# A change to a kernel

A Trainium2 kernel in raw Bass for eight cores. Each change is traced through the code before it is run; then its result is given, and at the end why.

## The inputs

From the reference program:

~~~python
D_MODEL = 1024
BATCH = 4
SEQ = 4096
DEPTH = 1
D_MIX = D_MODEL
W_A = D_MIX // 2
W_B = D_MIX - W_A
CHUNK = 128
HEADS_A = 8
DH_A = W_A // HEADS_A
SPATIAL_INIT_STD = 0.02
S5_GROUP = 16
S5_GROUPS = W_B // S5_GROUP
S5_STATE = 64
DT_MIN = 1e-3
DT_MAX = 1e-1
N_EXPERT_GROUPS = 4
EXPERTS_PER_GROUP = 8
TOP_K = 2
D_EXPERT = 256
PLE_DIM = 256
EPS = 1e-6
kernel_name = "hymba_gmlp_s5_hmoe_block"
def setup_inputs(seed: int = 0) -> dict:
    key = jax.random.key(seed)
    ks = iter(jax.random.split(key, 40))
    L, D = DEPTH, D_MODEL
    G, P, C = S5_GROUPS, S5_STATE, S5_GROUP
    NG, EPG, F = N_EXPERT_GROUPS, EXPERTS_PER_GROUP, D_EXPERT
    nrm = lambda shape, std: jax.random.normal(next(ks), shape, jnp.float32) * std
    gain = lambda shape: 1.0 + nrm(shape, 0.02)
    n_idx = jnp.arange(P, dtype=jnp.float32)
    return {
        "x": nrm((BATCH, SEQ, D), 1.0),
        "p": nrm((L, BATCH, SEQ, PLE_DIM), 1.0),
        "norm1": gain((L, D)),
        "w_in": nrm((L, D, 2 * W_A + W_B), D ** -0.5),
        "sgu_norm": gain((L, W_A)),
        "w_spatial": nrm((L, HEADS_A, CHUNK, CHUNK), SPATIAL_INIT_STD),
        "b_spatial": gain((L, HEADS_A, CHUNK)),
        "a_re": -0.5 + nrm((L, G, P), 0.01),
        "a_im": math.pi * n_idx[None, None, :] + nrm((L, G, P), 0.01),
        "log_dt": jax.random.uniform(next(ks), (L, G), jnp.float32, math.log(DT_MIN), math.log(DT_MAX)),
        "b_re": nrm((L, G, P, C), (2 * C) ** -0.5),
        "b_im": nrm((L, G, P, C), (2 * C) ** -0.5),
        "c_re": nrm((L, G, C, P), (2 * P) ** -0.5),
        "c_im": nrm((L, G, C, P), (2 * P) ** -0.5),
        "d_skip": nrm((L, W_B), 1.0),
        "w_glu": nrm((L, W_B, 2 * W_B), W_B ** -0.5),
        "b_glu": nrm((L, 2 * W_B), 0.02),
        "out_norm_a": gain((L, W_A)),
        "out_norm_b": gain((L, W_B)),
        "w_out": nrm((L, D_MIX, D), D_MIX ** -0.5),
        "norm2": gain((L, D)),
        "w_coarse": nrm((L, D, NG), D ** -0.5),
        "b_coarse": nrm((L, NG), 0.01),
        "w_fine": nrm((L, NG, D, EPG), D ** -0.5),
        "b_fine": nrm((L, NG, EPG), 0.01),
        "w_gate_e": nrm((L, NG, EPG, D, F), D ** -0.5),
        "w_up_e": nrm((L, NG, EPG, D, F), D ** -0.5),
        "w_down_e": nrm((L, NG, EPG, F, D), F ** -0.5),
        "norm3": gain((L, D)),
        "w_ple_gate": nrm((L, D, D), D ** -0.5),
        "w_ple_proj": nrm((L, PLE_DIM, D), PLE_DIM ** -0.5),
        "final_norm": gain((D,)),
    }
~~~

## The kernel

This version passes the check below. Parts that the changes do not touch are left out, as marked.

~~~python
import math
import numpy as np
import ml_dtypes
from contextlib import ExitStack
import concourse.bass as bass
import concourse.mybir as mybir
from concourse.bass_utils import run_bass_kernel_spmd
F32 = mybir.dt.float32
BF16 = mybir.dt.bfloat16
I32 = mybir.dt.int32
AF = mybir.ActivationFunctionType
ALU = mybir.AluOpType
SAME_ENG_WAIT = True
N_DMA_SEMS = 132
DMA_CLS = {"hw": (0, 12), "sw": (12, 8), "w0": (20, 8), "wl": (28, 8), "gat": (36, 8), "sct": (44, 8), "out": (52, 8), "xgat": (60, 2), "xsct": (62, 2), "xwl": (64, 2)}
# ... lines 16 to 20 left out
NB = 10
NBB = 7
NCOL = 152
NTAIL = 24
BASE = 16512
TOP = 229344
WSZ = 128 * 6144
# ... lines 28 to 30 left out
def _is_psum_key(k):
    if isinstance(k, tuple):
# ... lines 33 to 53 stand in the diff
        self.hi = hi
    def take(self, shape, dtype):
        n = 4 if dtype in (F32, I32) else 2
        for d in shape[1:]:
            n *= d
        off = self.cur
        self.cur = off + (n + 31) // 32 * 32
        assert self.cur <= self.hi, (shape, self.cur, self.hi)
        return off
class Prog:
    def __init__(self, nc):
        self.nc = nc
# ... lines 66 to 73 stand in the diff
        self.bounds = {}
        self.keep = set()
# ... lines 76 to 102 stand in the diff
        op.signal = False
        op.seq = 0
# ... lines 105 to 111 stand in the diff
            deps.update(s["pw"])
            if _is_psum_key(k):
# ... lines 114 to 127 left out
        for k in pwrites:
# ... lines 129 to 138 left out
            deps.update(s["pw"])
            deps.update(s["war"])
            s["w"].append(op.idx)
# ... lines 142 to 153 stand in the diff
            self.last[eng] = op.idx
        op.deps = deps
        self.ops.append(op)
        return op
    def barrier(self):
        deps = set(self.last.values()) | set(self.dmas_since_barrier)
        self.dmas_since_barrier = []
# ... lines 161 to 166 stand in the diff
        ops = self.ops
        def skip_same(dop, op):
            return dop.eng == op.eng and (not op.is_dma) and (dop.eng == "pe" or not SAME_ENG_WAIT)
        for op in ops:
            for d in op.deps:
                dop = ops[d]
# ... lines 173 to 187 stand in the diff
                need = {}
                for d in op.deps:
                    dop = ops[d]
                    if dop.is_dma:
                        key = ("d", dop.slot)
                        val = dop.target
                    else:
                        if skip_same(dop, op):
                            continue
                        key = ("e", dop.eng)
# ... lines 198 to 200 left out
                if op.is_dma:
                    key = ("d", op.slot)
# ... lines 203 to 205 left out
                for key, val in need.items():
                    if waited.get(key, 0) >= val:
                        continue
                    waited[key] = val
                    sem = dsem[key[1]] if key[0] == "d" else sems[key[1]]
# ... lines 211 to 214 left out
                if op.is_dma:
                    ins.then_inc(dsem[op.slot], 16)
# ... lines 217 to 228 left out
            while pos < len(st):
# ... lines 230 to 242 left out
                with eng.register(f"flag_{eng_name}_{blk}") as r:
# ... lines 244 to 249 left out
                    with eng.Else():
                        own = sum(1 for o in group if o.signal and not o.is_dma)
                        if own:
                            if seq0:
                                eng.wait_ge(sems[eng_name], seq0)
                            eng.sem_inc(sems[eng_name], own)
                        for k in sorted({o.slot for o in group if o.is_dma}):
                            if dma0.get(k, 0):
                                eng.wait_ge(dsem[k], dma0[k])
                            eng.sem_inc(dsem[k], 16 * sum(1 for o in group if o.is_dma and o.slot == k))
                waited.clear()
                waited.update(kept)
        with nc.Block() as block:
# ... lines 263 to 272 left out
            def _(e):
# ... lines 274 to 278 left out
            def _(e):
                run("sp", e)
        self.es.close()
    def _rw(self, out, ins, pw):
        reads = []
        for x in ins:
            if isinstance(x, V):
                reads.extend(x.keys)
        if pw:
# ... lines 288 to 306 stand in the diff
            kw["scale"] = self._a(scale)
        if bias is not None:
            kw["bias"] = self._a(bias)
        rw = self._rw(out, (a, scale, bias), pw)
        if accum is not None:
# ... lines 312 to 333 stand in the diff
        oap = self._a(out)
        iap = self._a(a)
# ... lines 336 to 342 stand in the diff
                                                        bounds_check=self.bounds[most], oob_is_err=False),
                 reads=list(table.keys) + list(idx.keys), writes=list(out.keys), is_dma=True, cls=cls)
    def scatter(self, table, idx, a, most, cls="sct"):
        self.add("pool", lambda e: e.indirect_dma_start(out=table.ap, out_offset=bass.IndirectOffsetOnAxis(ap=idx.ap, axis=0),
                                                        in_=a.ap, in_offset=None, bounds_check=self.bounds[most], oob_is_err=False),
                 reads=list(a.keys) + list(idx.keys), pwrites=list(table.keys), is_dma=True, cls=cls)
def pipeline(nt, stages, t0=0):
    ns = len(stages)
    for step in range(nt - t0 + ns - 1):
        for s_ in reversed(range(ns)):
            t = t0 + step - s_
# ... lines 354 to 360 stand in the diff
    din("x", [NTOK, 1024]); din("xprev", [NTOK, 1024]); din("p", [NTOK, 256])
    din("w_in", [1024, 1536]); din("w_glu", [512, 1024]); din("w_out", [1024, 1024])
# ... lines 363 to 374 left out
    yd = V(nc.dram_tensor("yd", [2 * NTOK, 1024], F32, kind="Internal").ap(), "yd")
    P.mem = Mem(BASE, TOP)
    ident = P.tile([128, 128], F32, "ident")
# ... lines 378 to 384 stand in the diff
    wts = P.tile([128, 2, 16], F32, "wts", es=es_t)
    gidx = P.tile([128, NCOL], I32, "gidx", es=es_t)
    sidx = P.tile([128, NCOL], I32, "sidx", es=es_t)
# ... lines 388 to 392 left out
    for e_ in range(NE):
        P.flags[("x", e_)] = fl[:, e_:e_ + 1]
        P.flags[("xa", e_)] = fl[:, e_:e_ + 1]
# ... lines 396 to 439 stand in the diff
            n *= d
        v = t[:, 0:n]
        if len(shape) == 3:
            return v.re("p (a b) -> p a b", a=shape[1])
        if len(shape) == 4:
            return v.re("p (a b c) -> p a b c", a=shape[1], b=shape[2])
# ... lines 446 to 456 stand in the diff
    kf = newt(); P.ts(kf, kf1, -MAGIC, ALU.add)
    LN2_HI = 0.693359375; LN2_LO = -2.12194440e-4
    r0 = newt(); P.stt(r0, kf, -LN2_HI, ldt, ALU.mult, ALU.add)
# ... lines 460 to 491 left out
    for _ in range(4):
# ... lines 493 to 505 left out
    Bbr = newt(S3); Bbi = newt(S3)
    cmul(Bbr, Bbi, kr.us(2).bc(S3), ki.us(2).bc(S3), bre, bim, S3)
    pwr = newt((128, 16, 8)); pwi = newt((128, 16, 8))
# ... lines 509 to 515 left out
    rvr = newt((128, 16, 8)); rvi = newt((128, 16, 8))
# ... lines 517 to 524 left out
    ivr = newt(); ivi = newt()
# ... lines 526 to 531 left out
    while n < NSEG:
        sh = (128, 16, n)
# ... lines 534 to 586 stand in the diff
    Xi2 = [P.tile([128, 16, NCH + 1], BF16, f"Xi{i}", es=es_a) for i in range(2)]
    xin_r = P.tile([128, 16], F32, "xin_r", es=es_a); xin_i = P.tile([128, 16], F32, "xin_i", es=es_a)
    P.add("dve", lambda e: e.memset(xin_r.ap, 0.0), writes=["xin_r"])
    P.add("dve", lambda e: e.memset(xin_i.ap, 0.0), writes=["xin_i"])
    ds2 = [P.tile([128, 8, 8, 16], BF16, f"ds_bf{i}", es=es_a) for i in range(2)]
# ... lines 592 to 608 stand in the diff
    psZ = [P.ptile([128, 512], F32, f"psZa{i}", es=es_ps) for i in range(2)]
    psA = P.ptile([128, 2, 512], F32, "psA", es=es_ps)
    psB = P.ptile([128, 2, 512], F32, "psB", es=es_ps)
# ... lines 612 to 616 left out
    def A_front(blk):
        main = blk >= 2
        src = I["x"] if main else I["xprev"]
# ... lines 620 to 653 left out
    def A_level1(blk, halves=(0, 1)):
        main = blk >= 2
        ub = Ub2[blk % 2]
        Xr = Xr2[blk % 2]; Xi = Xi2[blk % 2]
# ... lines 658 to 692 left out
    def A_out(blk, part):
        t0 = (blk % 2) * 1024
        zb = Zb2[blk % 2]; ub = Ub2[blk % 2]
        Xr = Xr2[blk % 2]; Xi = Xi2[blk % 2]
        yT = ub.re("p (ct j) c -> p ct j c", ct=4)
        if part == 0:
            for ct in range(4):
                def pY(hh, ct=ct):
                    return psZ[hh] if ct % 2 == 0 else (psAf if hh == 0 else psBf)[:, 0:512]
                ds_ = ds2[ct % 2]; yp_ = ypre2[ct % 2]
# ... lines 703 to 717 stand in the diff
            pq = psN_bank(ct % 2)
            for j in range(8):
                P.tr(pq[:, j * 128:(j + 1) * 128], y_bf[:, j, ct * 128:(ct + 1) * 128], identb)
# ... lines 721 to 754 left out
    A_out(2, 0)
    A_level1(3, halves=(1,))
# ... lines 757 to 765 stand in the diff
    Winu = Winuv[:, :, 0:512].rk("Winu"); Winv = Winuv[:, :, 512:1024].rk("Winv")
    P.dma(Winu, I["w_in"][:, 0:512].rearrange("(c p) f -> p c f", p=128), q="pool")
# ... lines 768 to 777 stand in the diff
    sgu_bc = P.tile([128, 512], F32, "sgu_bc", es=es_b)
    P.dma(sgu_bc, I["gvec"][5:6, 0:512].partition_broadcast(128).rearrange("p a n -> p (a n)"))
# ... lines 780 to 791 left out
    xsb = ring(2, [128, 1024], F32, "xsb"); xsb2 = ring(2, [128, 1024], F32, "xsc")
    hst = ring(2, [128, 1024], F32, "hst")
    xnbt = ring(2, [128, 1024], BF16, "xnbt"); xnTt = ring(2, [128, 8, 128], BF16, "xnTt")
    sqb = P.tile([128, 1024], BF16, "sqb", es=es_b)
    NS = 3
    ssb = [ring(NS, [128, 1], F32, f"ssb{j}_") for j in range(3)]
    stb = [ring(NS, [128, 1], F32, f"stb{j}_") for j in range(3)]
    srb = [ring(NS, [128, 1], F32, f"srb{j}_") for j in range(3)]
# ... lines 800 to 808 left out
    def hdr(t):
        return V(hd[t * 128:(t + 1) * 128, :], ("hd", t))
    def b_s0(t):
        P.dma(xsb[t % 2], I["x"][t * 128:(t + 1) * 128, :])
# ... lines 813 to 819 stand in the diff
        P.cp(xnTt[t % 2], psTt, eng="dve")
    def b_s2(t):
# ... lines 822 to 832 left out
        for hh in range(8):
# ... lines 834 to 846 left out
    def b_s7(t):
        cols = slice(t * 128, (t + 1) * 128)
        for hh in range(2):
            o = psD[:, hh * 512:(hh + 1) * 512]
            for kk in range(8):
                lhs = mTa[t % 2][:, kk, :] if kk < 4 else mixTb[:, kk - 4, cols]
                P.mm(o, lhs, Wout[:, kk, hh * 512:(hh + 1) * 512], kk == 0, kk == 7)
        P.tt(hst[t % 2], xsb2[t % 2], psD, ALU.add)
        P.dma(hdr(t), hst[t % 2])
# ... lines 856 to 867 stand in the diff
    cst = P.tile([128, 384], F32, "cst", es=es_n)
    P.dma(cst, I["cst"])
# ... lines 870 to 875 left out
    xfs = ringn(3, [128, 1024], F32, "xf")
# ... lines 877 to 886 left out
    def hk2(t):
        return hin[t % 4]
    def n_sg(t):
        P.dma(hin[t % 4], hdr(t))
        if t % 4 == 2 and NBB + t // 4 < NB:
            wload(NBB + t // 4)
    def n_s0(t):
# ... lines 894 to 900 stand in the diff
    def n_s2(t):
        for dc in range(8):
            P.tr(psH[t % 2][:, dc, :], xhi[t % 3][:, dc * 128:(dc + 1) * 128], identb)
# ... lines 904 to 908 left out
    def n_s3(t):
        terms = []
        for dc in range(8):
            terms += [(hiTt[t % 2][:, dc, :], wrh[:, dc, :]), (hiTt[t % 2][:, dc, :], wrl[:, dc, :]), (loTt[t % 2][:, dc, :], wrh[:, dc, :])]
        for n_, (l_, r_) in enumerate(terms):
# ... lines 914 to 920 stand in the diff
    def reduce_x(out, in_, op):
        P.add("dve", lambda e: e.tensor_reduce(out=out.ap, in_=in_.ap, axis=AXX, op=op),
              reads=list(in_.keys), writes=list(out.keys))
# ... lines 924 to 931 left out
    S4 = (128, 16, 4); S8 = (128, 16, 8)
# ... lines 933 to 990 left out
    slot = rt([128, 2, 16])
    for k, Mk in enumerate((M1, M2)):
        Mf = Mk.re("p t g e -> p t (g e)")
        P.tt(Mf, Mf, slots, ALU.mult)
        reduce_x(slot[:, k, :], Mf, ALU.add)
    ha = rt([128, 32]); P.ts(ha, slot.re("p k t -> p (k t)"), 1.0 / 128, ALU.mult, s2=-HB, op1=ALU.add)
# ... lines 997 to 1006 stand in the diff
            j = qd * 8 + jj
            P.ts(rh[:, jj, :], io152, hi_[:, j:j + 1], ALU.is_equal, s2=rowv[:, j:j + 1], op1=ALU.mult, pw=True)
# ... lines 1009 to 1012 left out
    row = rt([128, NCOL]); P.stt(row, psIdx[:, 0:NCOL], -1.0, emp, ALU.add, ALU.add)
    P.cp(sidx, row, eng="act")
    P.ts(emp, row, float(NTOK) - 0.5, ALU.is_gt, s2=-float(NTOK), op1=ALU.mult)
    P.tt(gidx, row, emp, ALU.add)
    P.barrier()
# ... lines 1018 to 1021 left out
    stg = ringm(3, [128, 2048], F32, "stg")
# ... lines 1023 to 1059 left out
        for hh in range(2):
# ... lines 1061 to 1066 left out
        P.blk = blk
        for c, col in enumerate(cols):
            P.gather(half(xgX, c), xnd, gidx[:, col:col + 1], NTOK - 1, cls=cls)
        P.blk = None
    def extra(cols, blk, k, scls):
        P.blk = blk
# ... lines 1073 to 1078 left out
        P.blk = None
# ... lines 1080 to 1094 left out
        e_, j = pieces[n]
        src = I["wall"][e_ * WSZ:(e_ + 1) * WSZ].rearrange("(p n) -> p n", p=128)[:, j * 2048:(j + 1) * 2048]
# ... lines 1097 to 1105 left out
    for _ in range(3):
# ... lines 1107 to 1131 left out
        for lag, fn_ in ((0, m_w), (5, m_g), (6, lambda e_: cast_point(3 * e_)), (6, m_d), (6, lambda e_: cast_point(3 * e_ + 1)), (3, m_t), (4, m_u), (6, lambda e_: cast_point(3 * e_ + 2))):
            if 0 <= st_ - lag < NE:
                fn_(st_ - lag)
    P.blk = "tail"
# ... lines 1136 to 1144 left out
    def tload(i):
        k = i % 2
        def fn(e):
            with e.register(f"tl{i}") as r:
# ... lines 1149 to 1152 left out
                got = e.get_value_cache().lookup(v * 4)
# ... lines 1154 to 1161 left out
        P.blk = "tail"
    P.blk = None
    P.keep = set()
    P.barrier()
    es_ps.close()
# ... lines 1167 to 1172 stand in the diff
        return [P.tile(shape, dt, f"{name}{i}", es=es_3) for i in range(n)]
    pst = ring3(3, [128, 256], F32, "ptst"); pbf = ring3(2, [128, 256], BF16, "pbf")
    xh3 = ring3(2, [128, 1024], BF16, "xh3"); x3T = ring3(2, [128, 8, 128], BF16, "x3T")
# ... lines 1176 to 1178 left out
    NS3 = 3
    ss3 = [ring3(NS3, [128, 1], F32, f"ss3{j}_") for j in range(2)]
    st3 = [ring3(NS3, [128, 1], F32, f"st3{j}_") for j in range(2)]
    sr3 = [ring3(NS3, [128, 1], F32, f"sr3{j}_") for j in range(2)]
# ... lines 1183 to 1187 left out
    def hk_(t):
        return hrow[t % NH]
# ... lines 1190 to 1195 left out
    def c_s0(t):
        for k in range(2):
            P.stt(hk_(t), ygs[k][t % 2], wts[:, k, t:t + 1], hk_(t), ALU.mult, ALU.add)
# ... lines 1199 to 1205 stand in the diff
        for kk in range(2):
            P.tr(pslot(t)[:, kk, :], pbf[t % 2][:, kk * 128:(kk + 1) * 128], identb)
# ... lines 1208 to 1214 left out
        for hh in range(2):
# ... lines 1216 to 1226 left out
        P.actf(sq3, hk_(t), AF.Square, accum=ss3[1][t % NS3])
# ... lines 1228 to 1232 left out
    P.barrier()
    es_ps.close()
    P.emit(final_wait_keys=["OUT"])
# ... lines 1236 to 1243 left out
    hm = np.zeros((128, 2), np.float32); hm[:64, 0] = 1; hm[64:, 1] = 1
# ... lines 1245 to 1305 left out
~~~

## The check

Each version is built for the chip and then run in the instruction-level simulator with its race detector on. The run must end, and the outputs must be finite and agree with the reference within bounds. A version can fail by a data race, a semaphore race, a deadlock, NaN or inf, wrong values, a read of memory that it has not written, or a refusal by the build. The simulator fills memory that was never written with NaN and refuses most reads of bytes that still belong to an earlier tile. The race detector takes semaphore waits and drains, with what follows from them, as order. Queue order serves between TensorE's matmuls and transposes, except in the row-tile case below; on another engine it does not order a compute instruction's write after an earlier compute instruction's read, whatever the distance. It also counts as data races, when nothing orders them, two engines on one PSUM bank and 32-partition quadrant, reads included; two matmuls from different row tiles of one tiling mode into one bank and quadrant; and two Pool instructions in which different Q7 cores both read or both write the same 16 partitions, the cores being counted from each operand's start partition. A wait on an engine's compute instruction covers its earlier compute instructions. Most reads of SBUF or PSUM bytes last written under another tensor's name are refused, padding included.

## Change 1, to the kernel above

~~~diff
--- before.py
+++ after.py
@@ -33,21 +33,31 @@
         k = k[0]
     return isinstance(k, str) and k.startswith("ps")
 class Op:
-    __slots__ = ("eng", "fn", "deps", "signal", "seq", "is_dma", "slot", "target", "idx", "blk")
+    __slots__ = ("eng", "fn", "deps", "signal", "seq", "is_dma", "slot", "target", "idx", "blk", "seg", "cls", "cost", "grp", "size")
+KEYT = {}
 class V:
-    def __init__(self, ap, keys):
+    def __init__(self, ap, keys, t=None):
         self.ap = ap
         self.keys = tuple(keys) if isinstance(keys, (list, tuple)) else (keys,)
+        self.t = t
     def __getitem__(self, idx):
-        return V(self.ap[idx], self.keys)
+        return V(self.ap[idx], self.keys, self.t)
     def rk(self, *keys):
-        return V(self.ap, keys)
+        if self.t is not None:
+            for k in keys:
+                assert KEYT.setdefault(k, self.t) == self.t, k
+        return V(self.ap, keys, self.t)
     def re(self, pattern, **kw):
-        return V(self.ap.rearrange(pattern, **kw), self.keys)
+        return V(self.ap.rearrange(pattern, **kw), self.keys, self.t)
     def bc(self, shape):
-        return V(self.ap.broadcast_to(list(shape)), self.keys)
+        return V(self.ap.broadcast_to(list(shape)), self.keys, self.t)
     def us(self, d):
-        return V(self.ap.unsqueeze(d), self.keys)
+        return V(self.ap.unsqueeze(d), self.keys, self.t)
+def _n(x):
+    n = 1
+    for d in x.ap.shape[1:]:
+        n *= d
+    return n
 class Mem:
     def __init__(self, lo, hi):
         self.cur = lo
@@ -66,8 +76,12 @@
         self.ops = []
         self.es = ExitStack()
         self.st = {}
-        self.dma_uses = [0] * N_DMA_SEMS
-        self.cls_n = {}
+        self.tiles = []
+        self.seg = 0
+        self.sched = set()
+        self.pbank = 0
+        self.grp = 0
+        self.mmg = 0
         self.mem = None
         self.blk = None
         self.flags = {}
@@ -76,27 +90,56 @@
         self.uid = 0
         self.last = {}
         self.dmas_since_barrier = []
-    def tile(self, shape, dtype, key=None, es=None):
+    def claim(self, key, lo, hi):
+        t = len(self.tiles)
+        inherit = set()
+        for old in self.tiles:
+            if old["lo"] < hi and lo < old["hi"]:
+                inherit |= old["ops"]
+                old["live"] = False
+        self.tiles.append({"lo": lo, "hi": hi, "ops": set(), "inherit": inherit, "live": True, "key": key})
+        assert key not in KEYT, key
+        KEYT[key] = t
+        return t
+    def tile(self, shape, dtype, key=None, es=None, track=True):
         self.uid += 1
         name = f"t{self.uid}"
-        t = self.nc.alloc_sbuf_tensor_at(name, list(shape), dtype, offset=(es or self.mem).take(shape, dtype))
-        return V(t[:], key or name)
+        off = (es or self.mem).take(shape, dtype)
+        n = 4 if dtype in (F32, I32) else 2
+        for d in shape[1:]:
+            n *= d
+        t = self.nc.alloc_sbuf_tensor_at(name, list(shape), dtype, offset=off)
+        key = key or name
+        return V(t[:], key, self.claim(key, off, off + n) if track else None)
     def ptile(self, shape, dtype, key=None, es=None):
         self.uid += 1
         name = f"p{self.uid}"
-        t = (es or self.es).enter_context(self.nc.psum_tensor(name, list(shape), dtype))
-        return V(t[:], key or name)
+        n = 4 if dtype in (F32, I32) else 2
+        for d in shape[1:]:
+            n *= d
+        es = es or self.es
+        t = es.enter_context(self.nc.psum_tensor(name, list(shape), dtype))
+        at = self.pbank
+        self.pbank += (n + 2047) // 2048
+        def back():
+            self.pbank = at
+        es.callback(back)
+        key = key or name
+        lo = (1 << 24) + at * 2048
+        return V(t[:], key, self.claim(key, lo, lo + (n + 2047) // 2048 * 2048))
     def _s(self, k):
         s = self.st.get(k)
         if s is None:
             s = self.st[k] = {"w": [], "r": [], "war": [], "pw": [], "pr": [], "blk": None}
+            if k in KEYT:
+                s["war"] = list(self.tiles[KEYT[k]]["inherit"])
         if self.blk != s["blk"]:
             if self.blk is not None:
                 s["pw"] = list(set(s["pw"] + s["w"]))
                 s["pr"] = list(set(s["pr"] + s["r"] + s["war"]))
             s["blk"] = self.blk
         return s
-    def add(self, eng, fn, reads=(), writes=(), pwrites=(), is_dma=False, extra_deps=(), cls=None):
+    def add(self, eng, fn, reads=(), writes=(), pwrites=(), is_dma=False, extra_deps=(), cls=None, cost=None, grp=None, size=0):
         op = Op()
         op.eng = eng
         op.fn = fn
@@ -105,7 +148,19 @@
         op.is_dma = is_dma
         op.idx = len(self.ops)
         op.blk = self.blk
+        op.seg = self.seg
+        op.cost = cost if cost is not None else {"pe": 100, "act": 500, "dve": 200, "pool": 500, "sp": 300}[eng]
+        op.size = size
+        if grp is None:
+            self.grp += 1
+            grp = self.grp
+        op.grp = grp
         deps = set(extra_deps)
+        for k in tuple(reads) + tuple(writes) + tuple(pwrites):
+            if k in KEYT:
+                tl = self.tiles[KEYT[k]]
+                assert tl["live"], k
+                tl["ops"].add(op.idx)
         for k in reads:
             s = self._s(k)
             deps.update(s["w"])
@@ -142,12 +197,7 @@
         deps.discard(op.idx)
         if is_dma:
             cls = cls or ("sw" if eng == "pool" else "hw")
-            base, cnt = DMA_CLS[cls]
-            k = self.cls_n.get(cls, 0)
-            self.cls_n[cls] = k + 1
-            op.slot = base + k % cnt
-            self.dma_uses[op.slot] += 1
-            op.target = 16 * self.dma_uses[op.slot]
+            op.cls = cls
             if cls != "w0":
                 self.dmas_since_barrier.append(op.idx)
         elif fn is not None:
@@ -161,6 +211,87 @@
         for e in ("pe", "act", "dve", "pool", "sp"):
             self.add(e, None, extra_deps=deps)
         self.st = {k: v for k, v in self.st.items() if k in self.keep}
+        for tl in self.tiles:
+            tl["ops"] = set()
+            tl["inherit"] = set()
+        self.seg += 1
+    def arrange(self, ops):
+        own = {op.idx: op for op in ops}
+        units = {}
+        for op in ops:
+            units.setdefault((op.eng, op.grp), []).append(op)
+        uid = {}
+        ulist = []
+        for u in units.values():
+            for op in u:
+                uid[op.idx] = len(ulist)
+            ulist.append(u)
+        nu = len(ulist)
+        preds = [set() for _ in range(nu)]
+        succs = [set() for _ in range(nu)]
+        for op in ops:
+            for d in op.deps:
+                if d in own and uid[d] != uid[op.idx]:
+                    preds[uid[op.idx]].add(uid[d])
+                    succs[uid[d]].add(uid[op.idx])
+        cost = [sum(op.cost for op in u) for u in ulist]
+        eng = [u[0].eng for u in ulist]
+        dma = [u[0].is_dma for u in ulist]
+        full = [cost[i] + (2000 + ulist[i][0].size // 250 if dma[i] else 0) for i in range(nu)]
+        order = sorted(range(nu), key=lambda i: ulist[i][0].idx)
+        tail = [0] * nu
+        left = [len(x) for x in succs]
+        stack = [i for i in range(nu) if left[i] == 0]
+        while stack:
+            i = stack.pop()
+            tail[i] = full[i] + max([tail[j] + (60 if eng[j] == eng[i] else 180) for j in succs[i]], default=0)
+            for p in preds[i]:
+                left[p] -= 1
+                if left[p] == 0:
+                    stack.append(p)
+        wait = [len(x) for x in preds]
+        est = [0] * nu
+        avail = {}
+        for i in order:
+            if wait[i] == 0:
+                avail.setdefault(eng[i], []).append(i)
+        free = {}
+        dma_free = 0
+        out = []
+        done = 0
+        while done < nu:
+            best = None
+            for e, lst in avail.items():
+                if not lst:
+                    continue
+                f = free.get(e, 0)
+                t = max(f, min(est[i] for i in lst))
+                if best is None or t < best[0]:
+                    best = (t, e)
+            t, e = best
+            lst = avail[e]
+            pick = max((i for i in lst if est[i] <= t + 40), key=lambda i: (tail[i], -ulist[i][0].idx))
+            lst.remove(pick)
+            start = max(t, est[pick])
+            free[e] = start + cost[pick]
+            end = free[e]
+            if dma[pick]:
+                sz = ulist[pick][0].size
+                b = max(end, dma_free)
+                dma_free = b + sz // 300
+                end = dma_free + 2000
+            out.append((start, done, pick))
+            done += 1
+            for j in succs[pick]:
+                lag = 0 if eng[j] == "pe" and e == "pe" else (60 if eng[j] == e and not dma[pick] else 180)
+                est[j] = max(est[j], end + lag)
+                wait[j] -= 1
+                if wait[j] == 0:
+                    avail.setdefault(eng[j], []).append(j)
+        streams = {}
+        for _, _, i in out:
+            streams.setdefault(eng[i], []).extend(ulist[i])
+        return streams
     def emit(self, final_wait_keys=()):
         nc = self.nc
         self.add("sp", None, reads=final_wait_keys)
@@ -173,15 +304,35 @@
                 if dop.is_dma or skip_same(dop, op):
                     continue
                 dop.signal = True
-        cnt = {}
-        for op in ops:
-            if op.signal and not op.is_dma:
-                cnt[op.eng] = cnt.get(op.eng, 0) + 1
-                op.seq = cnt[op.eng]
         engs = ["pe", "act", "dve", "pool", "sp"]
+        streams = {e: [] for e in engs}
+        for seg in range(self.seg + 1):
+            part = [op for op in ops if op.seg == seg]
+            got = {e: [op for op in part if op.eng == e] for e in engs}
+            if seg in self.sched:
+                head = [op for op in part if op.fn is None]
+                got = self.arrange([op for op in part if op.fn is not None])
+                for e in engs:
+                    got[e] = got.get(e, []) + [op for op in head if op.eng == e]
+            for e in engs:
+                streams[e].extend(got[e])
+        cls_n = {}
+        dma_uses = [0] * N_DMA_SEMS
+        for e in engs:
+            n = 0
+            for op in streams[e]:
+                if op.is_dma:
+                    base, c = DMA_CLS[op.cls]
+                    k = cls_n.get(op.cls, 0)
+                    cls_n[op.cls] = k + 1
+                    op.slot = base + k % c
+                    dma_uses[op.slot] += 1
+                    op.target = 16 * dma_uses[op.slot]
+                elif op.signal:
+                    n += 1
+                    op.seq = n
         sems = {e: self.es.enter_context(nc.semaphore(f"sem_{e}")) for e in engs}
         dsem = [self.es.enter_context(nc.semaphore(f"dsem{i}")) for i in range(N_DMA_SEMS)]
-        streams = {e: [op for op in ops if op.eng == e] for e in engs}
         def run(eng_name, eng):
             waited = {}
             def one(op):
@@ -288,19 +439,26 @@
             return dict(reads=reads, pwrites=list(out.keys))
         return dict(reads=reads, writes=list(out.keys))
     @staticmethod
+    def _c(eng, n, k):
+        if eng == "dve":
+            return int(65 + max(110, k * n))
+        if eng == "act":
+            return int(210 + 0.83 * n)
+        return int(150 + 2.0 * n) if n > 1 else 450
+    @staticmethod
     def _a(x):
         return x.ap if isinstance(x, V) else x
     def tt(self, out, a, b, op, eng="dve", pw=False):
-        self.add(eng, lambda e: e.tensor_tensor(out=out.ap, in0=a.ap, in1=b.ap, op=op), **self._rw(out, (a, b), pw))
+        self.add(eng, lambda e: e.tensor_tensor(out=out.ap, in0=a.ap, in1=b.ap, op=op), cost=self._c(eng, _n(out), 1.14), **self._rw(out, (a, b), pw))
     def ts(self, out, a, s1, op0, s2=None, op1=None, eng="dve", pw=False):
         kw = {}
         if op1 is not None:
             kw["op1"] = op1
         self.add(eng, lambda e: e.tensor_scalar(out=out.ap, in0=a.ap, scalar1=self._a(s1), scalar2=self._a(s2), op0=op0, **kw),
-                 **self._rw(out, (a, s1, s2), pw))
+                 cost=self._c(eng, _n(out), 0.6) if eng == "dve" else 250, **self._rw(out, (a, s1, s2), pw))
     def stt(self, out, a, s, b, op0, op1, pw=False):
         self.add("dve", lambda e: e.scalar_tensor_tensor(out=out.ap, in0=a.ap, scalar=self._a(s), in1=b.ap, op0=op0, op1=op1),
-                 **self._rw(out, (a, s, b), pw))
+                 cost=self._c("dve", _n(out), 1.2), **self._rw(out, (a, s, b), pw))
     def actf(self, out, a, func, scale=None, bias=None, accum=None, pw=False):
         kw = {}
         if scale is not None:
@@ -312,22 +470,25 @@
             kw["accum_out"] = accum.ap
             rw.setdefault("writes", [])
             rw["writes"] = list(rw["writes"]) + list(accum.keys)
-        self.add("act", lambda e: e.activation(out=out.ap, in_=a.ap, func=func, **kw), **rw)
+        self.add("act", lambda e: e.activation(out=out.ap, in_=a.ap, func=func, **kw), cost=self._c("act", _n(out), 1) + (190 if accum is not None else 0), **rw)
     def cp(self, out, a, eng="dve", pw=False):
         if eng == "act":
-            self.add("act", lambda e: e.copy(out=out.ap, in_=a.ap), **self._rw(out, (a,), pw))
+            self.add("act", lambda e: e.copy(out=out.ap, in_=a.ap), cost=self._c("act", _n(out), 1), **self._rw(out, (a,), pw))
         else:
-            self.add(eng, lambda e: e.tensor_copy(out=out.ap, in_=a.ap), **self._rw(out, (a,), pw))
+            self.add(eng, lambda e: e.tensor_copy(out=out.ap, in_=a.ap), cost=self._c(eng, _n(out), 0.8), **self._rw(out, (a,), pw))
     def mm(self, out, lhsT, rhs, start, stop):
+        if start:
+            self.grp += 1
+            self.mmg = self.grp
         self.add("pe", lambda e: e.matmul(out.ap, lhsT=lhsT.ap, rhs=rhs.ap, start=start, stop=stop),
-                 reads=list(lhsT.keys) + list(rhs.keys), pwrites=list(out.keys))
+                 reads=list(lhsT.keys) + list(rhs.keys), pwrites=list(out.keys), grp=self.mmg, cost=30 + int(0.42 * _n(rhs)))
     def tr(self, out, a, ident):
         self.add("pe", lambda e: e.transpose(out=out.ap, in_=a.ap, identity=ident.ap),
-                 reads=list(a.keys) + list(ident.keys), pwrites=list(out.keys))
+                 reads=list(a.keys) + list(ident.keys), pwrites=list(out.keys), cost=85)
     def scan(self, out, d0, d1, init):
         self.add("dve", lambda e: e.tensor_tensor_scan(out=out.ap, data0=d0.ap, data1=d1.ap, initial=self._a(init),
                                                         op0=ALU.mult, op1=ALU.add),
-                 **self._rw(out, (d0, d1, init), True))
+                 cost=int(65 + 4.1 * _n(out)), **self._rw(out, (d0, d1, init), True))
     def recip(self, out, a):
         self.add("dve", lambda e: e.reciprocal(out=out.ap, in_=a.ap), **self._rw(out, (a,), False))
     def dma(self, out, a, q="sp", pw=False, cls=None, **kw):
@@ -336,7 +497,10 @@
         rd = list(a.keys) if isinstance(a, V) else []
         wk = list(out.keys) if isinstance(out, V) else ["OUT"]
         which = dict(pwrites=wk) if (pw or not isinstance(out, V)) else dict(writes=wk)
-        self.add(q, lambda e: e.dma_start(out=oap, in_=iap, **kw), reads=rd, is_dma=True, cls=cls, **which)
+        size = 4
+        for d in oap.shape:
+            size *= d
+        self.add(q, lambda e: e.dma_start(out=oap, in_=iap, **kw), reads=rd, is_dma=True, cls=cls, size=size, cost=(1000 if q == "pool" else 400), **which)
     def gather(self, out, table, idx, most, cls="gat"):
         self.add("pool", lambda e: e.indirect_dma_start(out=out.ap, out_offset=None, in_=table.ap,
                                                         in_offset=bass.IndirectOffsetOnAxis(ap=idx.ap, axis=0),
@@ -354,7 +518,9 @@
             if t0 <= t < nt:
                 stages[s_](t)
 def build_program(nc):
+    KEYT.clear()
     P = Prog(nc)
+    P.sched = {0, 2}
     I = {}
     def din(name, shape, dt=F32):
         I[name] = nc.dram_tensor(name, list(shape), dt, kind="ExternalInput").ap()
@@ -378,7 +544,8 @@
     identb = P.tile([128, 128], BF16, "identb")
     P.dma(ident, I["ident"])
     P.cp(identb, ident)
-    gbc = P.tile([128, 1024], F32, "gbc")
+    GOFF = P.mem.cur
+    gbc = [P.tile([128, 1024], F32, "gbc")]
     mixTb = P.tile([128, 4, NTOK], BF16, "mixTb", es=Mem(TOP - 16384, TOP))
     HLO = P.mem.cur + 32
     es_t = Mem(HLO, TOP)
@@ -396,44 +563,44 @@
     P.flags["tail"] = tfl
     wrf = P.tile([128, 8, 36], F32, "wrf", es=es_t)
     HEND = es_t.cur
-    def load_gain(row, n=1024, col0=0):
-        P.dma(gbc[:, 0:n], I["gvec"][row:row + 1, col0:col0 + n].partition_broadcast(128).rearrange("p a n -> p (a n)"))
+    def load_gain(row):
+        gbc[0] = P.tile([128, 1024], F32, f"gbc_{row}", es=Mem(GOFF, TOP))
+        P.dma(gbc[0], I["gvec"][row:row + 1, :].partition_broadcast(128).rearrange("p a n -> p (a n)"))
     nhalf = P.tile([128, 1], F32, "nhalf")
     P.add("dve", lambda e: e.memset(nhalf.ap, -0.5), writes=["nhalf"])
     def rstd_from_ss(ss, n, tmp, out):
         P.ts(tmp, ss, 1.0 / n, ALU.mult, s2=EPS, op1=ALU.add, eng="pool")
         P.tt(out, tmp, nhalf, ALU.pow, eng="pool")
-    def norm_tm(src, dst_bf, scratch, ss, tmp, rstd, lo_bf=None, xf=None):
-        P.actf(scratch, src, AF.Square, accum=ss)
-        rstd_from_ss(ss, 1024, tmp, rstd)
-        if lo_bf is None:
-            P.stt(dst_bf, src, rstd, gbc, ALU.mult, ALU.mult)
-        else:
-            P.stt(xf, src, rstd, gbc, ALU.mult, ALU.mult)
-            P.cp(dst_bf, xf, eng="act")
-            P.tt(lo_bf, xf, dst_bf, ALU.subtract)
-    es_a = Mem(HLO, TOP - 16384)
+    es_a = Mem(HEND, TOP - 16384)
     sm = lambda shape, key=None, dt=F32: P.tile(shape, dt, key, es=es_a)
     NSEG = 64
     NCH = 128
     rho = P.tile([128, 16], F32, "rho", es=es_a)
     Rr = P.tile([128, 16, NSEG], F32, "Rr", es=es_a); Ri = P.tile([128, 16, NSEG], F32, "Ri", es=es_a)
-    QTp = P.tile([128, 32, 2, 128], BF16, "QTp", es=es_a)
+    QT = P.tile([128, 16, 2, 128], BF16, "QT", es=es_a)
     MT = P.tile([128, 32, 128], BF16, "MT", es=es_a)
     PT = P.tile([128, 16, 2, 128], BF16, "PT", es=es_a)
     Wins = P.tile([128, 8, 512], BF16, "Wins", es=es_a)
     P.dma(Wins, I["w_in"][:, 1024:1536].rearrange("(c p) f -> p c f", p=128), q="pool")
     gT1 = P.tile([128, 8], F32, "gT1", es=es_a); P.dma(gT1, I["gT"])
+    Ub2 = [P.tile([128, 32, 128], BF16, f"Ub{i}", es=es_a) for i in range(2)]
+    Zb2 = [P.tile([128, 32, 8, 16], BF16, f"Zb{i}", es=es_a) for i in range(2)]
+    xT_blk = P.tile([128, 8, 1024], BF16, "xTblk", es=es_a)
+    xst = [P.tile([128, 1024], F32, f"xst{i}", es=es_a) for i in range(2)]
+    xnb = [P.tile([128, 1024], BF16, f"xnb{i}", es=es_a) for i in range(4)]
+    sq_scr = P.tile([128, 1024], BF16, "sq_scr", es=es_a)
+    sst = [P.tile([128, 1], F32, f"ss{i}", es=es_a) for i in range(2)]
+    stmp = [P.tile([128, 1], F32, f"stmp{i}", es=es_a) for i in range(2)]
+    srs = [P.tile([128, 1], F32, f"srs{i}", es=es_a) for i in range(2)]
     es_s = Mem(es_a.cur, es_a.hi)
     sm = lambda shape, key=None, dt=F32: P.tile(shape, dt, key, es=es_s)
-    hmask = sm([128, 2], "hmask"); P.dma(hmask, I["hmask"])
     are = sm([128, 16]); aim = sm([128, 16]); ldt = sm([128, 16])
     P.dma(are, I["are"]); P.dma(aim, I["aim"]); P.dma(ldt, I["ldt"])
     bre = sm([128, 16, 16]); bim = sm([128, 16, 16]); cre = sm([128, 16, 16]); cim = sm([128, 16, 16])
     for t, n in ((bre, "bre"), (bim, "bim"), (cre, "cre"), (cim, "cim")):
         P.dma(t.re("p a b -> p (a b)"), I[n])
     maskM = sm([128, 128]); P.dma(maskM, I["maskM"])
-    ctmp = [sm([128, 2048]) for _ in range(4)]
+    ctmp = [sm([128, 1024]) for _ in range(4)]
     def view(t, shape):
         n = 1
         for d in shape[1:]:
@@ -446,11 +613,15 @@
         return v
     def newt(shape=(128, 16)):
         return sm(list(shape))
-    def cmul(orr, oi, ar, ai, br_, bi_, shape):
+    def cmul(orr, oi, ar, ai, br_, bi_, shape, neg=False):
         t1, t2, t3, t4 = [view(t, shape) for t in ctmp]
         P.tt(t1, ar, br_, ALU.mult); P.tt(t2, ai, bi_, ALU.mult)
         P.tt(t3, ar, bi_, ALU.mult); P.tt(t4, ai, br_, ALU.mult)
-        P.tt(orr, t1, t2, ALU.subtract, pw=True); P.tt(oi, t3, t4, ALU.add, pw=True)
+        P.tt(orr, t1, t2, ALU.subtract, pw=True)
+        if neg:
+            P.stt(oi, t3, -1.0, t4, ALU.mult, ALU.subtract, pw=True)
+        else:
+            P.tt(oi, t3, t4, ALU.add, pw=True)
     MAGIC = 12582912.0
     kf0 = newt(); P.ts(kf0, ldt, 1.0 / math.log(2.0), ALU.mult)
     kf1 = newt(); P.ts(kf1, kf0, MAGIC, ALU.add)
@@ -534,53 +705,46 @@
         cmul(Rr[:, :, n:2 * n], Ri[:, :, n:2 * n], Rr[:, :, 0:n], Ri[:, :, 0:n],
              Rr[:, :, n - 1:n].bc(sh), Ri[:, :, n - 1:n].bc(sh), sh)
         n *= 2
-    S4 = (128, 16, 8, 16)
-    PNr = newt(S4); PNi = newt(S4)
-    cmul(PNr, PNi, rvr.us(3).bc(S4), rvi.us(3).bc(S4), Bbr.us(2).bc(S4), Bbi.us(2).bc(S4), S4)
-    QNr = newt(S4); QNi = newt(S4)
-    cmul(QNr, QNi, pwr.us(3).bc(S4), pwi.us(3).bc(S4), cre.us(2).bc(S4), cim.us(2).bc(S4), S4)
-    QMr = newt(S4); QMi = newt(S4)
-    cmul(QMr, QMi, QNr, QNi, ivr.us(2).us(3).bc(S4), ivi.us(2).us(3).bc(S4), S4)
-    QMp = newt((128, 32, 2, 128))
-    QTv = QTp.re("p (gp h) r c -> p gp h r c", h=2)
-    QMv = QMp.re("p (gp h) r c -> p gp h r c", h=2)
-    for h in range(2):
-        hm = hmask[:, h:h + 1]
-        P.ts(QTv[:, :, h, 0, :], QNr.re("p g j c -> p g (j c)"), hm, ALU.mult, pw=True)
-        P.ts(QTv[:, :, h, 1, :], QNi.re("p g j c -> p g (j c)"), hm, ALU.mult, s2=-1.0, op1=ALU.mult, pw=True)
-        P.ts(QMv[:, :, h, 0, :], QMr.re("p g j c -> p g (j c)"), hm, ALU.mult, pw=True)
-        P.ts(QMv[:, :, h, 1, :], QMi.re("p g j c -> p g (j c)"), hm, ALU.mult, s2=-1.0, op1=ALU.mult, pw=True)
-    with ExitStack() as es_sp:
-        ps_m = [P.ptile([128, 4, 128], F32, f"ps_m{i}", es=es_sp) for i in range(2)]
-        ps_t = [P.ptile([128, 4, 128], F32, f"ps_t{i}", es=es_sp) for i in range(2)]
-        for q4 in range(8):
+    S4 = (128, 8, 8, 16)
+    PN = [newt(S4) for _ in range(2)]
+    QN = [newt(S4) for _ in range(2)]
+    QM = [newt(S4) for _ in range(2)]
+    es_sp = ExitStack()
+    ps_m = [P.ptile([128, 4, 128], F32, f"ps_m{i}", es=es_sp) for i in range(2)]
+    ps_t = [P.ptile([128, 4, 128], F32, f"ps_t{i}", es=es_sp) for i in range(2)]
+    for part in range(2):
+        gs = slice(part * 8, part * 8 + 8)
+        cmul(PN[0], PN[1], rvr[:, gs].us(3).bc(S4), rvi[:, gs].us(3).bc(S4), Bbr[:, gs].us(2).bc(S4), Bbi[:, gs].us(2).bc(S4), S4)
+        cmul(QN[0], QN[1], pwr[:, gs].us(3).bc(S4), pwi[:, gs].us(3).bc(S4), cre[:, gs].us(2).bc(S4), cim[:, gs].us(2).bc(S4), S4)
+        cmul(QM[0], QM[1], QN[0], QN[1], ivr[:, gs].us(2).us(3).bc(S4), ivi[:, gs].us(2).us(3).bc(S4), S4, neg=True)
+        P.cp(QT[:, gs, 0, :], QN[0].re("p g j c -> p g (j c)"), eng="act", pw=True)
+        P.actf(QT[:, gs, 1, :], QN[1].re("p g j c -> p g (j c)"), AF.Copy, scale=-1.0, pw=True)
+        for q4 in range(4):
             pm = ps_m[q4 % 2]
             for k_ in range(4):
-                g = q4 * 4 + k_
-                gp = g // 2
-                P.mm(pm[:, k_, :], PNr[:, gp].re("p i c -> p (i c)"), QMp[:, g, 0, :], True, False)
-                P.mm(pm[:, k_, :], PNi[:, gp].re("p i c -> p (i c)"), QMp[:, g, 1, :], False, True)
-            P.tt(MT[:, q4 * 4:(q4 + 1) * 4, :], pm, maskM.us(1).bc((128, 4, 128)), ALU.mult, pw=True)
-        for q2 in range(8):
+                gp = q4 // 2 * 4 + k_
+                hp = slice(64 * (q4 % 2), 64 * (q4 % 2) + 64)
+                for ri in range(2):
+                    P.mm(pm[:, k_, :], PN[ri][hp, gp].re("p i c -> p (i c)"), QM[ri][hp, gp].re("p j c -> p (j c)"), ri == 0, ri == 1)
+            p0 = part * 8 + q4 // 2 * 4
+            P.tt(MT.re("p (q h) c -> p h q c", h=2)[:, q4 % 2, p0:p0 + 4, :], pm, maskM.us(1).bc((128, 4, 128)), ALU.mult, pw=True)
+        for q2 in range(4):
             pt_ = ps_t[q2 % 2]
             for k_ in range(2):
-                gp = q2 * 2 + k_
-                for ri, pn in ((0, PNr), (1, PNi)):
-                    P.tr(pt_[:, 2 * k_ + ri, :], pn[:, gp].re("p i c -> p (i c)"), ident)
-            P.cp(PT[:, q2 * 2:(q2 + 1) * 2].re("p a b c -> p (a b) c"), pt_, eng="act", pw=True)
-        P.barrier()
-    P.barrier()
+                for ri in range(2):
+                    P.tr(pt_[:, 2 * k_ + ri, :], PN[ri][:, q2 * 2 + k_].re("p i c -> p (i c)"), ident)
+            gp0 = part * 8 + q2 * 2
+            P.cp(PT[:, gp0:gp0 + 2].re("p a b c -> p (a b) c"), pt_, eng="act", pw=True)
+    es_sp.close()
     Wglu = P.tile([128, 4, 1024], BF16, "Wglu", es=es_a)
+    dg_bc = P.tile([128, 1024], F32, "dg_bc", es=es_a)
     P.dma(Wglu, I["w_glu"].rearrange("(c p) f -> p c f", p=128), q="pool")
     bglu_bc = P.tile([128, 1024], F32, "bglu_bc", es=es_a)
     P.dma(bglu_bc, I["bglu"].partition_broadcast(128).rearrange("p a n -> p (a n)"))
-    dsk_bc = gbc[:, 0:512].rk("gbcA")
+    dsk_bc = dg_bc[:, 0:512].rk("dsk")
     P.dma(dsk_bc, I["gvec"][5:6, 512:1024].partition_broadcast(128).rearrange("p a n -> p (a n)"))
-    gob_bc = gbc[:, 512:1024].rk("gbcB")
+    gob_bc = dg_bc[:, 512:1024].rk("gob")
     P.dma(gob_bc, I["gvec"][4:5, 512:1024].partition_broadcast(128).rearrange("p a n -> p (a n)"))
-    xT_blk = P.tile([128, 8, 1024], BF16, "xTblk", es=es_a)
-    Zb2 = [P.tile([128, 32, 8, 16], BF16, f"Zb{i}", es=es_a) for i in range(2)]
-    Ub2 = [P.tile([128, 32, 128], BF16, f"Ub{i}", es=es_a) for i in range(2)]
     T1 = P.tile([128, 8, NSEG], F32, "T1", es=es_a); T2 = P.tile([128, 8, NSEG], F32, "T2", es=es_a)
     TA = P.tile([128, 8, NSEG], F32, "TA", es=es_a); TB = P.tile([128, 8, NSEG], F32, "TB", es=es_a)
     Xr2 = [P.tile([128, 16, NCH + 1], BF16, f"Xr{i}", es=es_a) for i in range(2)]
@@ -592,17 +756,11 @@
     ypre2 = [P.tile([128, 8, 128], F32, f"ypre{i}", es=es_a) for i in range(2)]
     y_bf = P.tile([128, 8, 512], BF16, "y_bf", es=es_a)
     obn = y_bf
-    xst = [P.tile([128, 1024], F32, f"xst{i}", es=es_a) for i in range(2)]
-    xnb = [P.tile([128, 1024], BF16, f"xnb{i}", es=es_a) for i in range(4)]
-    sq_scr = P.tile([128, 1024], BF16, "sq_scr", es=es_a)
     gas = [P.tile([128, 512], F32, f"ga{i}", es=es_a) for i in range(3)]
     gss = [P.tile([128, 512], F32, f"gs{i}", es=es_a) for i in range(3)]
     sst3 = [P.tile([128, 1], F32, f"ssg{i}", es=es_a) for i in range(3)]
-    stmp3 = [P.tile([128, 1], F32, f"stg{i}", es=es_a) for i in range(3)]
+    stmp3 = [P.tile([128, 1], F32, f"sgB{i}", es=es_a) for i in range(3)]
     srs3 = [P.tile([128, 1], F32, f"srg{i}", es=es_a) for i in range(3)]
-    sst = [P.tile([128, 1], F32, f"ss{i}", es=es_a) for i in range(2)]
-    stmp = [P.tile([128, 1], F32, f"stmp{i}", es=es_a) for i in range(2)]
-    srs = [P.tile([128, 1], F32, f"srs{i}", es=es_a) for i in range(2)]
     cr1 = P.tile([128, 8], F32, "cr1", es=es_a); cr2 = P.tile([128, 8], F32, "cr2", es=es_a)
     es_ps = ExitStack()
     psN = P.ptile([128, 4, 512], BF16, "psN", es=es_ps)
@@ -703,15 +861,17 @@
                 for gl in range(8):
                     g = ct * 8 + gl
                     gp = g // 2
-                    o = pY(gl // 4)[:, (gl % 4) * 128:(gl % 4 + 1) * 128]
-                    P.mm(o, Xr[:, gp, 0:NCH], QTp[:, g, 0, :], True, False)
-                    P.mm(o, Xi[:, gp, 0:NCH], QTp[:, g, 1, :], False, False)
+                    o = pY(gl % 2)[:, (gl // 2) * 128:(gl // 2 + 1) * 128]
+                    hp = slice(64 * (g % 2), 64 * (g % 2) + 64)
+                    P.mm(o, Xr[hp, gp, 0:NCH], QT[hp, gp, 0, :], True, False)
+                    P.mm(o, Xi[hp, gp, 0:NCH], QT[hp, gp, 1, :], False, False)
                     P.mm(o, ub[:, g, :], MT[:, g, :], False, True)
                 P.tt(ds_, zb[:, ct * 8:(ct + 1) * 8], dsk_bc[:, ct * 128:(ct + 1) * 128].re("p (g c) -> p g c", g=8).us(2).bc((128, 8, 8, 16)), ALU.mult, eng="pool")
-                ypv = yp_.re("p j (g c) -> p g j c", g=8)
+                ypv = yp_.re("p j (q h c) -> p h q j c", q=4, h=2)
+                dsv = ds_.re("p (q h) j c -> p h q j c", h=2)
                 for hh in range(2):
                     yv = pY(hh).re("p (g j c) -> p g j c", g=4, j=8)
-                    P.tt(ypv[:, hh * 4:(hh + 1) * 4], yv, ds_[:, hh * 4:(hh + 1) * 4], ALU.add, pw=True)
+                    P.tt(ypv[:, hh], yv, dsv[:, hh], ALU.add, pw=True)
                 P.actf(y_bf[:, :, ct * 128:(ct + 1) * 128], yp_, GELU, pw=True)
             return
         for ct in range(4):
@@ -757,9 +917,9 @@
     A_out(2, 1)
     A_out(3, 0)
     A_out(3, 1)
-    P.barrier()
     es_ps.close()
     load_gain(0)
+    gain1 = gbc[0]
     P.dma(wrf, I["wr"].rearrange("(c p) f -> p c f", p=128))
     es_b = Mem(HEND + NBB * 12288, TOP - 16384)
     Winuv = P.tile([128, 8, 1024], BF16, "Winuv", es=es_b)
@@ -768,10 +928,11 @@
     P.dma(Winv, I["w_in"][:, 512:1024].rearrange("(c p) f -> p c f", p=128), q="pool")
     Wout = P.tile([128, 8, 1024], BF16, "Wout", es=es_b)
     P.dma(Wout, I["w_out"].rearrange("(c p) f -> p c f", p=128), q="pool")
-    wring = P.tile([128, NB * 6144], BF16, "wring", es=Mem(HEND, TOP))
+    wring = P.tile([128, NB * 6144], BF16, "wring", es=Mem(HEND, TOP), track=False)
     P.keep = {("W", k) for k in range(NB)}
     def wload(e_):
-        k = e_ % NB
+        k = e_
+        P.claim(("W", k), HEND + k * 12288, HEND + (k + 1) * 12288)
         P.dma(wring[:, k * 6144:(k + 1) * 6144].rk(("W", k)), I["wall"][e_ * WSZ:(e_ + 1) * WSZ].rearrange("(p n) -> p n", p=128),
               q="pool", cls="w0", max_dma_last_dim=8192)
     bsp = P.tile([128, 512], F32, "bsp", es=es_b); P.dma(bsp, I["bsp"])
@@ -813,7 +974,7 @@
         P.actf(sqb, xsb[t % 2], AF.Square, accum=ssb[0][t % NS])
         rstd3(0, t, 1024)
     def b_s1(t):
-        P.stt(xnbt[t % 2], xsb[t % 2], srb[0][t % NS], gbc, ALU.mult, ALU.mult)
+        P.stt(xnbt[t % 2], xsb[t % 2], srb[0][t % NS], gain1, ALU.mult, ALU.mult)
         for dc in range(8):
             P.tr(psTt[:, dc, :], xnbt[t % 2][:, dc * 128:(dc + 1) * 128], identb)
     def b_s1b(t):
@@ -856,12 +1017,12 @@
         if t % 2 == 0 and t // 2 < NBB:
             wload(t // 2)
     pipeline(16, [b_s0, b_s1, b_s1b, b_s2, b_s3, b_s4, b_s5, b_s6, b_s6b, b_s7])
-    P.barrier()
     es_ps.close()
     RLO = HEND + NB * 12288
     es_m = Mem(RLO, TOP)
     ring = wring
     load_gain(1)
+    gain2 = gbc[0]
     es_n = Mem(RLO, TOP)
     br_bc = P.tile([128, 36], F32, "br_bc", es=es_n)
     P.dma(br_bc, I["br"].partition_broadcast(128).rearrange("p a n -> p (a n)"))
@@ -894,7 +1055,7 @@
         P.actf(sq2, hk2(t), AF.Square, accum=ss2[t % 3])
         rstd_from_ss(ss2[t % 3], 1024, st2[t % 3], sr2[t % 3])
     def n_s1(t):
-        P.stt(xfs[t % 3], hk2(t), sr2[t % 3], gbc, ALU.mult, ALU.mult)
+        P.stt(xfs[t % 3], hk2(t), sr2[t % 3], gain2, ALU.mult, ALU.mult)
         P.cp(xhi[t % 3], xfs[t % 3], eng="act")
         P.dma(V(xnd.ap[t * 128:(t + 1) * 128, :], "xnd"), xhi[t % 3], pw=True)
         P.tt(xlo[t % 2], xfs[t % 3], xhi[t % 3], ALU.subtract)
@@ -914,7 +1075,6 @@
             P.mm(psLG[t % 2][:, 0:36], l_, r_, n_ == 0, n_ == len(terms) - 1)
         P.tt(logit[:, t, :], psLG[t % 2][:, 0:36], br_bc, ALU.add, pw=True)
     pipeline(16, [n_sg, lambda t: None, n_s0, n_s1, n_s2, n_s2b, n_s3])
-    P.barrier()
     es_ps.close()
     rt = lambda shape, dt=F32: P.tile(shape, dt, None, es=es_r)
     AXX = mybir.AxisListType.X
@@ -997,10 +1157,10 @@
     hb = rt([128, 32]); P.ts(hb, ha, MAGIC2, ALU.add)
     hi_ = rt([128, 32]); P.ts(hi_, hb, -MAGIC2, ALU.add)
     lo_ = rt([128, 32]); P.stt(lo_, hi_, -128.0, slot.re("p k t -> p (k t)"), ALU.mult, ALU.add)
-    OHlo = [rt([128, 8, 128]) for _ in range(2)]
-    RH = [rt([128, 8, NCOL]) for _ in range(2)]
+    OHlo = [rt([128, 8, 128]) for _ in range(4)]
+    RH = [rt([128, 8, NCOL]) for _ in range(4)]
     for qd in range(4):
-        ol, rh = OHlo[qd % 2], RH[qd % 2]
+        ol, rh = OHlo[qd], RH[qd]
         sh = (128, 8, 128)
         P.tt(ol, lo_[:, qd * 8:(qd + 1) * 8].us(2).bc(sh), io128.us(1).bc(sh), ALU.is_equal)
         for jj in range(8):
@@ -1167,6 +1327,7 @@
     es_3 = Mem(HEND + 45056, TOP)
     NH = 9
     load_gain(2)
+    gain3 = gbc[0]
     gbc2 = P.tile([128, 1024], F32, "gbc2", es=es_3)
     P.dma(gbc2, I["gvec"][3:4, :].partition_broadcast(128).rearrange("p a n -> p (a n)"))
     def ring3(n, shape, dt, name):
@@ -1199,7 +1360,7 @@
         P.actf(sq3, hk_(t), AF.Square, accum=ss3[0][t % NS3])
         rstd_from_ss(ss3[0][t % NS3], 1024, st3[0][t % NS3], sr3[0][t % NS3])
     def c_s1(t):
-        P.stt(xh3[t % 2], hk_(t), sr3[0][t % NS3], gbc, ALU.mult, ALU.mult)
+        P.stt(xh3[t % 2], hk_(t), sr3[0][t % NS3], gain3, ALU.mult, ALU.mult)
         P.cp(pbf[t % 2], pst[t % 3], eng="act")
         for dc in range(8):
             P.tr(psT3[t % 2][:, dc, :], xh3[t % 2][:, dc * 128:(dc + 1) * 128], identb)
~~~

### Trace

1. Hunks in order.
- `Op`, `V`, `KEYT`: views carry a tile id; `rk` registers new keys.
- `claim`, `tile`, `ptile`, `_s`, `add`: a new tile inherits the ops of the tiles it overlaps as `war`; liveness assert; PSUM banks modelled by `pbank`.
- DMA slot and target move to `emit`, and they and `op.seq` are counted in stream order; `barrier` clears tile ops; `arrange` reorders segments `{0, 2}`; `mm` groups; costs.
- `gbc` is claimed anew per `load_gain`; `es_a` starts at `HEND`; `QTp` becomes `QT`; `Ub2`, `Zb2`, `xT_blk`, `xst`, `xnb` move before `es_s`; `hmask` goes; `ctmp` halves.
- Setup runs in two parts with 64-partition matmuls into `ps_m`; two barriers go; `dg_bc` is new.
- `A_out`: new bank and column map in `pY`, 64-partition operands.
- Three phase barriers go; `wring` is untracked and `("W", k)` claimed; `OHlo`, `RH` get four buffers.

2. Scheduled segments. With five barriers removed, segment 0 runs from the start to the barrier after `gidx`, unless an unprinted barrier intervenes. `blk` ops lie after it. Barrier ops (`fn is None`) are appended last per engine. Do their waits still cover everything? `self.last[eng]` is the last op in program order, and `arrange` may place an op behind it. The last routing ops (`gidx` on dve, `sidx` on act, the `psIdx` matmuls) end the long dependency chain, and each DMA is listed singly. A stray op scheduled behind them is possible but not shown.

3. DMA slots. Each class is counted in stream order; printed "hw" DMAs are on sp, "sw" and "w0" on pool. Targets rise by 16 per use of a slot. The slot-reuse wait sits in lines 203 to 205, left out. All streams are cut from one global order `out` that respects deps, so no cycle arises from the reorder.

4. Partial writes under reordering. The `pwrites` rule (lines 129 to 141) is mostly left out; whether two `pwrites` on one key are ordered is not visible. Does a group split matter? `grp=self.mmg` keeps a `start` matmul with its followers contiguous, so no other `start=True` enters between them. In `A_out` each group owns 128 columns and closes before the next opens; a later `start` clears bits, not data (the Trainium skill, PSUM — Partial Sum Buffer). Group order is therefore free.

5. Setup indices. q4=0: `hp` 0:64, `gp` 0..3, `pm` = `ps_m[0]`, `p0`=0, h=0, so MT groups 0, 2, 4, 6. q4=1: `hp` 64:128, `ps_m[1]`, groups 1, 3, 5, 7. Part 1, q4=3: `p0`=12, groups 25, 27, 29, 31. All 32 are written. `stt` gives (t3·−1) − t4 = −(t3+t4), the old sign. `S4` has 8·8·16 = 1024 elements, equal to `ctmp`; the `Rr` doubling peaks at 16·32 = 512. Each bank of `ps_m` receives one row tile only: rows 0:64 into bank 0, rows 64:128 into bank 1. The transposes go to `ps_t`, banks 2 and 3.

6. `A_out` indices. ct=0, gl=0: `pY(0)` columns 0:128, `hp` 0:64; gl=1: `pY(1)` 0:128, `hp` 64:128; gl=7: `pY(1)` 384:512. `ypv[:, hh]` has g = 2q+h, and `dsv` uses the same split, so values match. Inside one bank the two 64-row matmuls share a row tile; the third is a full 128-row matmul, another tiling mode, covered by queue order. For odd ct, `psAf[:, 0:512]` and `psBf[:, 0:512]` are distinct tiles. Earlier writers of these banks (`A_front`, `A_level1`) are left out; each was read by another engine under the same key before reuse.

7. PSUM reuse without the barrier. `es_sp` holds banks 0 to 3; the callbacks restore `pbank` to 0. `psN` is 4·512·2 = 4096 B, banks 0 and 1; `psZ` 2 and 3; `psA` 4, 5; `psB` 6, 7. `psN` inherits all ops of `ps_m`, including the dve reads into `MT`. Its first write depends on them through `war`. Whether the real allocator matches `pbank` is not printed.

8. Inheritance across two generations. `claim` adds `old["ops"]` for every overlapping tile, live or dead, so scratch `es_s`, phase A, B and N chain correctly. Does each key reach its tile? `rk` registers keys when `self.t` is set: "dsk", "gob", "Winu", "Winv". `_s` seeds `war` at first use. Tuple keys work as well. `("W", k)` is claimed before its DMA, so `wload(0)` waits on all phase A users of HEND..HEND+12288. `wload(7..9)` at t = 2, 6, 10 claims bytes of `Winuv` and `Wout`, whose ops are all recorded by then.

9. Liveness assert. `es_m` and `es_n` both start at `RLO`; `es_m` tiles are taken later. `gbc_0` overlaps `gbc` exactly, 4096 B, and phase A now reads `dg_bc`. What of `nhalf`? It is taken from `P.mem` at `P.mem.cur`, below `HLO` = cur+32, so it is clear of `es_t`. `mixTb` is claimed once; `es_n` may reach its bytes only after phase B. Duplicate names: "stg0..2" was renamed "sgB"; "ss0/1", "ssg", "ssb0_0", "ss30_0" differ; "xst", "xsb", "xsc" differ. Names in unprinted lines cannot be compared. `rt` tiles in `es_r` must not overlap `cst` or `logit` while those are read; `es_r` is left out.

10. DRAM hand-offs. `("hd", t)` is written in `b_s7` and read in `n_sg`; `self.st` now survives, giving the wait. `xnd` is read after the kept barrier.

11. Space. `es_a` hi = 229344 − 16384 = 212960. Before `es_s`: rho 64, Rr/Ri 8192, QT 8192, MT 8192, PT 8192, Wins 8192, gT1 32, Ub2 16384, Zb2 16384, xT 16384, xst 8192, xnb 8192, sq 2048, small 192 = 108832. After: Wglu 8192, dg 4096, bglu 4096, T 8192, Xr/Xi 4·4128 = 16512, xin 128, ds2 4096, ypre 8192, y_bf 8192, gas/gss 12288, small 352 = 74336. Sum 183168. HLO = 16512+512+256+4096+32 = 21408, which leaves 212960 − 21408 − 183168 = 8384 B for `es_t`. Printed `es_t` tiles: 128+608+608+1152 = 2496, plus a few unprinted ones. Scratch: ctmp 16384, six S4 24576, b/c 4096, Bb 2048, powers about 2048, small tiles; about 55 KB within a window above 74336. `OHlo` and `RH` grow by 2·4096+2·4864 = 17920 B in `es_r`; RLO = HEND+122880, leaving near 80 KB, against 35840 for these tiles.

12. Operand legality. Matmul operands at partition 64 start together, with output at partition 0. The `tt` into `ypv[:, hh]` has one PSUM input and three free dims. `actf` Copy with an immediate scale is ordinary.

13. Weighing. No printed line gives a certain fault. Possible ones, in order: a race from an unprinted access whose key is not registered, or from an op scheduled behind a barrier's `last`; a build assert on space or liveness in unprinted allocations. The riskiest new access is the `w0` DMA into `wring` over phase A bytes, closed by `P.claim(("W", k), ...)` with `s["war"] = list(...["inherit"])`. The forecast is a pass.

Verdict before the run: it passes the check (chance of passing: 57 in 100).

### Result

The version passed the check. It also gave the right result on a Trainium2 chip.

## Why change 1 passed

A near version failed with a data race:

~~~text
PsumBankConflict: PSUM bank conflict (core 0): PE WRITE(p160) and the earlier PE WRITE(p160) both use PSUM bank 0, partitions 0-31, and nothing orders them: the earlier instruction is PE instruction #18 and engine PE is only synchronized with PE instructions through #8. PSUM collision: two Tensor Engine matmuls from different row tiles (stationary operands at SBUF partitions 0 and 64, tiling mode 64x128) write the same PSUM bank quadrant (partitions 0-127 and 0-127) without ordering. The PE array runs different row tiles of one tiling mode concurrently; on trn2 this is NRT error 1004 (PSUM_COLLISION) at 4 or more fp32 columns per matmul and silently wrong sums at 1-2 columns.
[cut]
~~~

From that version to this one:

~~~diff
--- before.py
+++ after.py
@@ -723,10 +723,10 @@
             pm = ps_m[q4 % 2]
             for k_ in range(4):
-                gp = q4 * 2 + k_ // 2
-                hp = slice(64 * (k_ % 2), 64 * (k_ % 2) + 64)
+                gp = q4 // 2 * 4 + k_
+                hp = slice(64 * (q4 % 2), 64 * (q4 % 2) + 64)
                 for ri in range(2):
                     P.mm(pm[:, k_, :], PN[ri][hp, gp].re("p i c -> p (i c)"), QM[ri][hp, gp].re("p j c -> p (j c)"), ri == 0, ri == 1)
-            g0 = part * 16 + q4 * 4
-            P.tt(MT[:, g0:g0 + 4, :], pm, maskM.us(1).bc((128, 4, 128)), ALU.mult, pw=True)
+            p0 = part * 8 + q4 // 2 * 4
+            P.tt(MT.re("p (q h) c -> p h q c", h=2)[:, q4 % 2, p0:p0 + 4, :], pm, maskM.us(1).bc((128, 4, 128)), ALU.mult, pw=True)
         for q2 in range(4):
             pt_ = ps_t[q2 % 2]
@@ -862,5 +862,5 @@
                     g = ct * 8 + gl
                     gp = g // 2
-                    o = pY(gl // 4)[:, (gl % 4) * 128:(gl % 4 + 1) * 128]
+                    o = pY(gl % 2)[:, (gl // 2) * 128:(gl // 2 + 1) * 128]
                     hp = slice(64 * (g % 2), 64 * (g % 2) + 64)
                     P.mm(o, Xr[hp, gp, 0:NCH], QT[hp, gp, 0, :], True, False)
@@ -868,8 +868,9 @@
                     P.mm(o, ub[:, g, :], MT[:, g, :], False, True)
                 P.tt(ds_, zb[:, ct * 8:(ct + 1) * 8], dsk_bc[:, ct * 128:(ct + 1) * 128].re("p (g c) -> p g c", g=8).us(2).bc((128, 8, 8, 16)), ALU.mult, eng="pool")
-                ypv = yp_.re("p j (g c) -> p g j c", g=8)
+                ypv = yp_.re("p j (q h c) -> p h q j c", q=4, h=2)
+                dsv = ds_.re("p (q h) j c -> p h q j c", h=2)
                 for hh in range(2):
                     yv = pY(hh).re("p (g j c) -> p g j c", g=4, j=8)
-                    P.tt(ypv[:, hh * 4:(hh + 1) * 4], yv, ds_[:, hh * 4:(hh + 1) * 4], ALU.add, pw=True)
+                    P.tt(ypv[:, hh], yv, dsv[:, hh], ALU.add, pw=True)
                 P.actf(y_bf[:, :, ct * 128:(ct + 1) * 128], yp_, GELU, pw=True)
             return
~~~

The weakest place is the new 64-partition matmuls. The Trainium skill, PSUM — Partial Sum Buffer, states that TensorE writes from different row tiles of one tiling mode into one bank and quadrant collide, even at different columns. The message gives the same rule. `skip_same` emits no wait between two "pe" ops, so where TensorE waits for no other engine between two such matmuls, only the choice of bank separates them.

Here `pm = ps_m[q4 % 2]` and `hp = slice(64 * (q4 % 2), 64 * (q4 % 2) + 64)` share one index. Each `ps_m` tile is 4·128·4 = 2048 B, one bank, so rows 0:64 always write `ps_m[0]` and rows 64:128 always write `ps_m[1]`.

The near version had `hp = slice(64 * (k_ % 2), 64 * (k_ % 2) + 64)`. At q4=0, `pm[:, 0, :]` took operands at partition 0 and `pm[:, 1, :]` operands at partition 64, both in one bank. That matches "SBUF partitions 0 and 64, tiling mode 64x128" in bank 0; `p160` is likely `ps_m[0]`.

In `A_out`, `pY(gl // 4)` mixed both values of `g % 2` in one bank too, though with a full 128-row matmul between the two row tiles (the printed message does not name it). `pY(gl % 2)` ties bank to row tile. The earlier kernel used full 128-partition operands masked by `hmask`, so it had no second row tile.

The trace in hindsight. Steps 5 and 6 decided it: one row tile per bank in `ps_m` and `pY`. Step 13 ranked the `w0` DMA as riskiest; the near run points at the row tiles. Step 2 is false in "each DMA is listed singly": `if cls != "w0"` leaves the weight loads out, and `P.keep` carries their keys over the barrier. The index and byte counts of steps 5 to 7 and 11 recount correctly. Steps 2, 3, 4, 7 and 9, the claim in step 6 that each earlier write of those banks was read before reuse, and the `es_r` estimate in step 11, rested on left-out lines. The pass settles, for this build, the space and liveness asserts, the key names, and races from the reorder as the detector sees them.

To carry over. When a change cuts matmul operands to 64-partition halves, list for every PSUM bank the start partitions of the operands that write it. With no wait or explicit drain between the matmuls, each bank and quadrant must receive one row tile of that tiling mode.
